# Two-layer trunk of sequence mixers, memory cross-attention and feed-forward blocks

A Trainium2 kernel in Tile, and a series of changes to it. Each change is traced through the code, then its result is given.

The kernel keeps the residual stream `x` in SBUF as eight slices of 128 features by 520 columns, 512 prompt tokens and 8 single-step samples. Projections go through `mm`, which takes weights and activations already split into high and low parts, issues three matmuls per contraction step and column half, and writes the two column halves into two PSUM banks of a `pa` tile. In `mixer0` the S5 branch builds its operators with VectorE, TensorE and ScalarE, passes the kernel taps through the DRAM tile `kd` into `TPt`, scans the chunk states and emits outputs in `s5_emit`, while `fill` runs the input projections of the second branch between these stages. Working tiles rotate through tagged pools, such as seven `sop` slots, three `pa` slots and two `pb` slots. Semaphores are generated from the tile accesses, and a tile waits for a slot of its tag to be released.

## The inputs

The reference program's inputs, by name, type and shape:

~~~text
x_prompt: float32 [1, 512, 1024]
x_sample: float32 [8, 1, 1024]
cache_mem_k: float32 [2, 8, 256, 4, 256]
cache_mem_v: float32 [2, 8, 256, 4, 256]
state_s5_re: float32 [1, 8, 32, 64]
state_s5_im: float32 [1, 8, 32, 64]
state_hgrn: float32 [1, 8, 4, 128, 128]
state_conf: float32 [1, 8, 30, 1024]
state_ffn: float32 [2, 8, 2, 2816]
mem_prompt: float32 [1, 256, 1024]
norm_gains: float32 [2, 7, 1024]
w_ab_in: float32 [1, 1024, 2560]
w_ab_out: float32 [1, 1024, 1024]
s5_lambda_re: float32 [1, 32, 64]
s5_lambda_im: float32 [1, 32, 64]
s5_b_re: float32 [1, 32, 64, 16]
s5_b_im: float32 [1, 32, 64, 16]
s5_c_re: float32 [1, 32, 16, 64]
s5_c_im: float32 [1, 32, 16, 64]
s5_d: float32 [1, 512]
s5_log_dt: float32 [1, 32]
s5_w_glu: float32 [1, 512, 512]
s5_b_glu: float32 [1, 512]
hg_lb_logits: float32 [1, 512]
hg_gnorm: float32 [1, 512]
w_conf_in: float32 [1, 1024, 2048]
conf_dw: float32 [1, 31, 1024]
conf_dw_b: float32 [1, 1024]
conf_ln_g: float32 [1, 1024]
conf_ln_b: float32 [1, 1024]
w_conf_out: float32 [1, 1024, 1024]
w_xq: float32 [2, 1024, 1024]
w_xk: float32 [2, 1024, 1024]
w_xv: float32 [2, 1024, 1024]
w_xo: float32 [2, 1024, 1024]
w_ffn_in: float32 [2, 1024, 5632]
ffn_dw: float32 [2, 3, 2816]
ffn_dw_b: float32 [2, 2816]
w_ffn_out: float32 [2, 2816, 1024]
~~~

## The kernel

This version passes the check below. Parts that the changes do not touch are left out, as marked.

~~~python
import math
from contextlib import ExitStack
import numpy as np
import concourse.bass as bass
import concourse.tile as tile
from concourse import mybir
F32 = mybir.dt.float32
F32R = mybir.dt.float32r
I32 = mybir.dt.int32
AF = mybir.ActivationFunctionType
ALU = mybir.AluOpType
AX = mybir.AxisListType
PSUM = bass.MemoryType.PSUM
DRAM = bass.MemoryType.DRAM
P = 128
D = 1024
KC = D // P
LP = 512
NB = 8
NT = LP + NB
HALVES = ((256, 0, 256), (512, 256, 264))
HMAX = 264
TAIL = 3
FTAIL = 5
VP = (4, 1, 1)
RQ = (0,)
RF = ()
RC = ()
CUT0 = (2, 1)
CUTC = (2, 1)
CUTQ = (0, 1)
CUTF = (2, 1)
GW = (10, 11, 12, 13, 14)
HGRN = (('t', 0), ('L', (0, 1, 2, 3)), 0, ('L', (0, 1, 2, 3)), ('s', 0), ('t', 1), ('q', 0), 1, ('L', (0, 1, 2, 3)), ('s', 1), 2, ('q', 1), ('L', (0, 1, 2, 3)), ('t', 2), ('s', 2), ('q', 2), ('L', (0, 1, 2, 3)), ('L', (0, 1, 2, 3)), ('M',), ('o', 0), ('t', 3), ('L', (0, 1, 2, 3)), ('s', 3), ('q', 3), ('K', 0), 3, ('V', 0), ('K', 1), ('K', 2), ('V', 1), ('o', 2), ('N', 0), ('N', 1), 4, ('K', 3), ('V', 2), 5, ('V', 3), ('N', 2), ('N', 3), ('R',))
MEMN = (-1, -1, -1, -1)
MEMG = ((0, 1, 2, 3), ())
CPAIR = (1, 3)
NE = "VG"
LG = ((0, 0, 0), (0, 0, 0), (0, 1, 1))
POOL_TAPS = {1: 31, 4: 31, 6: 15}
CSTEP = 13
FILL = (4, 7)
NSOP = 7
START = (0, (0, 2, 0), 1, (2, 2, 0), (4, 4, 0), 2, (0, 4, 1), (4, 4, 1))
CVP = (0, 1, 0, 1, 0, 1, 0, 1, 0, 1, 0, 1, 0, 0, 0, 1)
SAFTER = ((), (), (), (0, 1), (2, 3), (4,), (5,), (6,))
ATT = 'p0 p1 s7 t0 m0 p2 t1 b0 b1 v0 b2 b3 p3 t2 b4 b5 t3 b6 b7 f0 v1'
DIRECT1 = 4
POOL_X = (3, 6, 7)
NPART = 6
DEPTH = 2
NM = 256
XH = 4
NFF = 22
QUARTERS = ((0, 6), (6, 12), (12, 17), (17, 22))
CW = 31
EPS = 1e-6
NG = 32
# ... lines 59 to 62 left out
HH = 4
G_MIX_PRE, G_MIX_POST, G_X_PRE, G_X_POST, G_FFN_PRE, G_FFN_POST, G_MEM = range(7)
_col = [0]
def _cols(n):
    a = _col[0]
    _col[0] += n
    return a
PC_G = _cols(DEPTH * 7 * KC)
PC_D = _cols(4)
PC_BG = _cols(4)
PC_LB = _cols(4)
PC_GN = _cols(4)
PC_CW = _cols(CW * KC)
PC_CB = _cols(KC)
PC_LG = _cols(KC)
PC_LNB = _cols(KC)
PC_FW = _cols(DEPTH * 3 * NFF)
PC_FB = _cols(DEPTH * NFF)
NPAR = _col[0]
_col[0] = 0
S_LR, S_LI, S_DT = _cols(16), _cols(16), _cols(16)
S_BR, S_BI, S_CR, S_CI = _cols(256), _cols(256), _cols(256), _cols(256)
S_H0 = _cols(256)
NS5P = _col[0]
NCONST = 256 + 128 + 8 + 1 + 8 + 8 + 1
NSLAB = 21
def trunk(ctx, tc, I, O, dbg=None):
    nc = tc.nc
    V, A, G, T = nc.vector, nc.scalar, nc.gpsimd, nc.tensor
    const = ctx.enter_context(tc.tile_pool(name="const", bufs=1))
    xres = ctx.enter_context(tc.tile_pool(name="xres", bufs=1))
    slabs = ctx.enter_context(tc.tile_pool(name="slabs", bufs=NSLAB))
    wpool = ctx.enter_context(tc.tile_pool(name="wpool", bufs=3))
    small = ctx.enter_context(tc.tile_pool(name="small", bufs=4))
    psA = ctx.enter_context(tc.tile_pool(name="psA", bufs=3, space=PSUM))
    psB = ctx.enter_context(tc.tile_pool(name="psB", bufs=2, space=PSUM))
    def slab(name, dt=F32, n=NT):
        return slabs.tile([P, n], dt, tag="slab", name=name)
    def halves(t):
        return [t[:, c0:c0 + m] for _, c0, m in HALVES]
    def xslab(name, hv):
        return slabs.tile([P, HMAX], F32R, tag="xn", name=name, bufs=32)[:, :HALVES[hv][2]]
    def pa(name):
        return psA.tile([P, 1024], F32, tag="pa", name=name)
    def pb(name):
        return psB.tile([P, 512], F32, tag="pb", name=name)
    def act(out, in_, f, **kw):
        A.activation(out, in_, f, **kw)
    def preload(f, src):
        t = small.tile([P, 1], F32, tag="tab", name="tab", bufs=1)
        act(t, src[:, 0:1], f, scale=0.0, bias=eps)
    def tt(e, out, a, b, op):
        e.tensor_tensor(out, a, b, op=op)
    def stt(out, in0, s, in1, op0, op1):
        V.scalar_tensor_tensor(out, in0, s, in1, op0=op0, op1=op1)
    def ts(e, out, in0, s1, s2, op0, op1=None):
        if op1 is None:
            e.tensor_scalar(out, in0, s1, None, op0=op0)
        else:
            e.tensor_scalar(out, in0, s1, s2, op0=op0, op1=op1)
    MUL, ADD, SUB = ALU.mult, ALU.add, ALU.subtract
    def f32(t):
        return t.bitcast(F32)
    par = const.tile([P, NPAR], F32, name="par")
    cst = const.tile([P, NCONST], F32, name="cst")
# ... lines 128 to 135 left out
    xt = xres.tile([P, KC, NT], F32, name="x")
    x = [xt[:, c] for c in range(KC)]
    def gain(l, kind, c):
        a = PC_G + (l * 7 + kind) * KC + c
        return par[:, a:a + 1]
    def pcol(base, c):
        return par[:, base + c:base + c + 1]
    def raw_w(src, nk=KC, n=P):
        raw = wpool.tile([P, nk, n], F32, tag="wraw", name="wraw", bufs=3)
        nc.sync.dma_start(raw, src)
        return raw
    def load_w(src, lo_eng=None, nk=KC, n=P, pool=None):
        raw = wpool.tile([P, nk, n], F32, tag="wraw", name="wraw", bufs=3)
        nc.sync.dma_start(raw, src)
        hi, lo = [], []
        step = nk if pool else (nk + 1) // 2
        for k0 in range(0, nk, step):
            m = min(step, nk - k0)
            if pool:
                h, w = (pool.tile([P, m, n], F32R, tag=t, name=t, bufs=FTAIL) for t in ("twh", "twl"))
            else:
                h = wpool.tile([P, m, n], F32R, tag="whi", name="whi", bufs=6)
                w = wpool.tile([P, m, n], F32R, tag="wlo", name="wlo", bufs=6)
            act(h, raw[:, k0:k0 + m], AF.Copy)
            tt(lo_eng or V, w, raw[:, k0:k0 + m], f32(h), SUB)
            hi += [h[:, k] for k in range(m)]
            lo += [w[:, k] for k in range(m)]
        return hi, lo
    def mm(ps, w, acts, hvs=(0, 1), last=True, first=True):
        wh, wl = w
        n = len(acts)
        for k, (hi, lo) in enumerate(acts):
            for i, (a, b) in enumerate(((wh, hi), (wh, lo), (wl, hi))):
                for hv in hvs:
                    o, _, m = HALVES[hv]
                    T.matmul(ps[:, o:o + m], a[k], b[hv],
                             start=first and k == 0 and i == 0,
                             stop=last and k == n - 1 and i == 2)
        return ps[:, 256:256 + NT]
    def project_first(acts, ws, raw=(), nrm=None, cut=0):
        pss = [pa("pf") for _ in ws]
        if nrm is not None:
            nrm.gather()
        for part in (slice(0, 2), slice(2, None)):
            for hv in range(2):
                for k in range(len(acts)):
                    for ps, w in list(zip(pss, ws))[part]:
                        mm(ps, (w[0][k:k + 1], w[1][k:k + 1]), acts[k:k + 1], (hv,),
                           first=k == 0, last=k == len(acts) - 1)
                if nrm is not None and (part.start or 0, hv) == cut:
                    nrm.finish()
        out = [ps[:, 256:256 + NT] for ps in pss]
        for i in raw:
            t = slab("raw")
# ... lines 190 to 192 left out
    def column_sums(accs, hv, issued=None):
        m = HALVES[hv][2]
        b = pb("pcs")
        for i, a in enumerate(accs):
            ins = T.matmul(b[:, :m], ones, a, start=i == 0, stop=i == len(accs) - 1)
        if issued is not None:
            issued.append(ins.ins if hasattr(ins, "ins") else ins)
        return b[:, :m]
    def rstd(accs, n, hv, y, s_, issued=None):
        y, s_ = halves(y)[hv], halves(s_)[hv]
        rstd_of(column_sums(accs, hv, issued), n, y, s_)
# ... lines 204 to 209 left out
        def __init__(self, n, engines=(G,), direct=1):
            self.n, self.engines, self.direct = n, engines, direct
            self.i, self.accs = [0, 0], [{}, {}]
# ... lines 213 to 227 left out
        def parts(self, hv):
            return [halves(a)[hv] for a in self.accs[hv].values()]
# ... lines 230 to 238 left out
    def split(src, g, name, lo_eng=None):
        a, b = [half_split(halves(src)[hv], g, name, hv, lo_eng) for hv in range(2)]
        return [a[0], b[0]], [a[1], b[1]]
    class Norm:
        def __init__(self, l, kind):
            self.l, self.kind = l, kind
            self.xs = [([None, None], [None, None]) for _ in range(KC)]
            self.sum = Sum(KC, tuple({'V': V, 'G': G}[c] for c in NE), 0)
            self.sq = [None] * KC
        def piece(self, c, hv):
            hi, lo = half_split(halves(x[c])[hv], gain(self.l, self.kind, c), "xn", hv)
            self.xs[c][0][hv], self.xs[c][1][hv] = hi, lo
        def squares(self, c, hv):
            if self.sq[c] is None:
# ... lines 253 to 255 left out
        def gather(self):
            for hv in range(2):
                for c in range(KC):
                    self.squares(c, hv)
        def finish(self):
            self.r, s_ = slab("rstd"), slab("rs")
            for hv in range(2):
                rstd(self.sum.parts(hv), D, hv, self.r, s_)
    def out_proj(w_of, acts, l, kind, nxt, first=(), part=None, also={}):
        s = Sum(KC)
        part = part or {}
        ys = [part[n] if n in part else slab("y") for n in range(KC)]
        def load(n):
            if n in part:
                return load_w(w_of(n)[:, 4:8], nk=4)
            return load_w(w_of(n))
        def evac(n, ps, sq, y, sl):
            if n in part:
# ... lines 274 to 278 left out
        def inputs(n):
            return acts[4:8] if n in part else acts
        for n in range(KC - TAIL):
            ps = first[n] if n < len(first) else mm(pa("po"), load(n), inputs(n))
            sq = slab("sqy")
            evac(n, ps, sq, ys[n], slice(0, NT))
            s.add(sq)
            for f in also.get(n, ()):
                f()
        tail(range(KC - TAIL, KC), ys, s, load, inputs, evac, nxt)
    def tail(ns, ys, s, load, inputs, evac, nxt):
        ws = [load(n) for n in ns]
        sqs = [slab("sqy") for _ in ns]
        for hv in range(2):
            _, c0, m = HALVES[hv]
            for i, n in enumerate(ns):
                ps = mm(pa("pt"), ws[i], inputs(n), (hv,))
                evac(n, ps, sqs[i], ys[n], slice(c0, c0 + m))
                s.add(sqs[i], (hv,))
# ... lines 298 to 302 left out
    class Boundary:
# ... lines 304 to 307 left out
        def half(self, hv, ys, s):
# ... lines 309 to 317 left out
            r = self.rp[:, cs]
            last = [None]
            def ordered(f, *args):
                with tc.issue_after(last[0]) if last[0] is not None else ExitStack():
                    i = f(*args)
                last[0] = i.ins if hasattr(i, "ins") else i
            def scaled(c):
                ordered(V.scalar_tensor_tensor, ys[c][:, cs], ys[c][:, cs], self.gains[c], r, MUL, MUL)
            def added(c):
                ordered(lambda: V.tensor_tensor(x[c][:, cs], x[c][:, cs], ys[c][:, cs], op=ADD))
                self.follow(c, hv, cs)
# ... lines 329 to 347 left out
    def mixer0(nxt):
        nc.sync.dma_start(par[:, :PC_D], I["par"][:, :PC_D])
        wu = []
        def load_x(c, n, hv):
            _, c0, m = HALVES[hv]
            nc.sync.dma_start(xt[:, c:c + n, c0:c0 + m], I["xT"][:, c:c + n, c0:c0 + m])
        for step in START:
            if isinstance(step, int):
                wu.append(load_w(I["w_ab_in"][step]))
            else:
                load_x(*step)
        nc.sync.dma_start(cst, I["cst"])
        nc.sync.dma_start(par[:, PC_D:], I["par"][:, PC_D:])
        nrm = Norm(0, G_MIX_PRE)
        xs = nrm.xs
        for hv in range(2):
            for c in range(KC):
                nrm.piece(c, hv)
        def perm(ap):
            return ap.rearrange("p (s k) -> p k s", s=TS5)
        def nat(ap):
            return ap.rearrange("p (k s) -> p k s", s=TS5)
        ya = [None] * 4
        yb = [None] * 4
        with ExitStack() as es:
            s5 = es.enter_context(tc.tile_pool(name="s5", bufs=1))
            dram = es.enter_context(tc.tile_pool(name="s5d", bufs=1, space=DRAM))
            us = []
            ud = dram.tile([512, LP], F32, name="ud")
            uds = dram.tile([512, NB], F32, name="uds")
            yd = dram.tile([512, LP], F32, name="yd")
            yds = dram.tile([512, NB], F32, name="yds")
            kd = dram.tile([2, 16, 16, 256], F32, name="kd")
            def in_u(ps):
# ... lines 382 to 387 left out
                nc.sync.dma_start(uds[f0:f0 + P, :], u[:, LP:])
                us.append(u)
            sp = s5.tile([P, NS5P], F32, name="sp")
            nc.sync.dma_start(sp, I["s5p"])
            PW = s5.tile([P, 2, 9, 16], F32, name="PW")
            PA = s5.tile([P, 2, 9, 16], F32, name="PA")
            PR = s5.tile([P, 2, 16, 8], F32, name="PR")
            PO = s5.tile([P, 2, 16, 8], F32, name="PO")
            Ut = s5.tile([P, NG, U5], F32, name="U")
            BB = s5.tile([P, 2, 16, 16], F32, name="BB")
            pt_ = [s5.tile([P, 16], F32, name=f"pt{i}") for i in range(8)]
            cm1 = s5.tile([P, 4, 16], F32, name="cm1")
            cm2 = s5.tile([P, 4, 16], F32, name="cm2")
            def cmul(e, o_r, o_i, a_r, a_i, b_r, b_i, t1, t2):
                tt(e, t1, a_r, b_r, MUL)
                tt(e, t2, a_i, b_i, MUL)
                tt(e, o_r, t1, t2, SUB)
                tt(e, t1, a_r, b_i, MUL)
                tt(e, t2, a_i, b_r, MUL)
                tt(e, o_i, t1, t2, ADD)
# ... lines 408 to 413 left out
            ei_ = s5.tile([P, 16], I32, name="expi")
# ... lines 415 to 427 left out
            def s5_powers():
# ... lines 429 to 472 left out
                def v(o):
                    return sp[:, o:o + 256].rearrange("p (j c) -> p j c", c=16)
                b1 = s5.tile([P, 16, 16], F32, tag="sop", name="b1", bufs=NSOP)
                b2 = s5.tile([P, 16, 16], F32, tag="sop", name="b2", bufs=NSOP)
# ... lines 477 to 485 left out
            def sop(shape, name):
                return s5.tile(shape, F32, tag="sop", name=name, bufs=NSOP)
# ... lines 488 to 491 left out
            def s5_ops(hf):
                js = slice(hf * 8, hf * 8 + 8)
                X = [sop([P, 8, 16, 8], f"X{i}") for i in range(2)]
                full = [P, 8, 16, 8]
                pr = [PR[:, i, js, :][:, :, None, :].to_broadcast(full) for i in range(2)]
                bb = [BB[:, i, js, :][:, :, :, None].to_broadcast(full) for i in range(2)]
                t = sop([P, 8, 16, 8], "tX")
                tt(V, X[0], pr[0], bb[0], MUL)
                tt(V, t, pr[1], bb[1], MUL)
                tt(V, X[0], X[0], t, SUB)
                tt(V, X[1], pr[0], bb[1], MUL)
                tt(V, t, pr[1], bb[0], MUL)
                tt(V, X[1], X[1], t, ADD)
                M = [sop([P, 8, P], f"M{i}") for i in range(2)]
                for i in range(2):
                    ps = pa("pM")
                    for j in range(8):
                        T.transpose(ps[:, j * P:(j + 1) * P], X[i][:, j].rearrange("p c s -> p (c s)"), ident)
                    act(M[i].rearrange("p j n -> p (j n)"), ps, AF.Copy)
                pk = pa("pK")
                for j in range(8):
                    for g2 in range(2):
                        gp = slice(g2 * 64, g2 * 64 + 64)
                        o = g2 * 512 + j * 16
                        for i in range(2):
                            T.matmul(pk[:, o:o + 16], X[i][gp, j].rearrange("p c s -> p (c s)"),
                                     (c_r, c_n)[i][gp, hf * 8 + j], start=i == 0, stop=i == 1)
                KT = s5.tile([P, 256], F32, tag="KT", name="KT", bufs=1)
                act(KT.rearrange("p (j g c) -> p g j c", g=2, c=16),
                    pk.rearrange("p (g n) -> p g n", g=2)[:, :, :128].rearrange("p g (j c) -> p g j c", c=16), AF.Copy)
                nc.scalar.dma_start(kd[hf, :, 0:8, :], KT)
                return M
            def s5_zero():
                z = slab("kz")
                G.memset(z[:112, :256], 0.0)
                for hf in range(2):
                    nc.sync.dma_start(kd[hf, :, 8:15, :], z[:112, :256])
            def s5_toeplitz(hf):
                for q in range(2):
                    raw = sop([P, 4, 256], "kts")
                    k0 = kd[hf]
                    src = bass.AP(k0.tensor, k0.offset + q * 1024, [[4096, 16], [256, 8], [1, 1024]])
                    nc.sync.dma_start(raw.rearrange("p t n -> p (t n)"), src)
                    act(TPt[hf][:, :, :, q * 4:q * 4 + 4], raw.rearrange("p t (g c) -> p g c t", c=16), AF.Copy)
            def s5_E(hf):
                js = slice(hf * 8, hf * 8 + 8)
                full = [P, 8, 16, 8]
                po = [PO[:, i, js, :][:, :, None, :].to_broadcast(full) for i in range(2)]
                cr, cn = (c[:, js][:, :, :, None].to_broadcast(full) for c in (c_r, c_n))
                E = [sop(full, f"E{i}") for i in range(2)]
                t = sop(full, "tE")
                tt(V, E[0], cr, po[0], MUL)
                tt(V, t, cn, po[1], MUL)
                tt(V, E[0], E[0], t, ADD)
                tt(V, E[1], cn, po[0], MUL)
                tt(V, t, cr, po[1], MUL)
                tt(V, E[1], E[1], t, SUB)
                return E
            Us = {}
            def s5_u(hf):
                gs = slice(hf * 16, hf * 16 + 16)
                rows = slice(hf * 256, hf * 256 + 256)
                nc.sync.dma_start(Ut[:, gs, NB:NB + NK5],
                                  ud[rows].rearrange("(g c) (s k) -> (c s) g k", c=16, s=TS5))
                samp = uds[rows].rearrange("(g c) b -> c g b", c=16)
                nc.sync.dma_start(Ut[7:P:8, gs, 0:NB], samp)
                nc.sync.dma_start(Ut[0:P:8, gs, NB + NK5:U5], samp)
                for g in range(16):
                    Us[hf, g] = Ut[:, hf * 16 + g]
            W = s5.tile([P, 2, 8, 128], F32, name="W")
            Ws = s5.tile([P, 2, 16, NB], F32, name="Ws")
            def s5_inputs(hf, M):
                for i in range(2):
                    ps = pa("pS")
                    pv = ps.rearrange("p (b n) -> p b n", b=2)[:, :, :4 * H5].rearrange(
                        "p b (j n) -> p b j n", n=H5)
                    for j in range(8):
                        for g2 in range(2):
                            T.matmul(pv[g2 * 64:g2 * 64 + 64, j // 4, j % 4, :],
                                     M[i][:, j, g2 * 64:g2 * 64 + 64], Us[hf, 2 * j + g2][:, 0:H5],
                                     start=True, stop=True)
                    for b in range(2):
                        j0 = hf * 8 + b * 4
                        dst = W[:, i].rearrange("p q (j b) -> p j b q", b=8)[:, j0:j0 + 4]
                        src = pv[:, b, :, NB:].rearrange("p j (b q) -> p j b q", q=8)
                        if i:
                            V.tensor_copy(dst, src)
                        else:
                            act(dst, src, AF.Copy)
                        act(Ws[:, i, j0:j0 + 4, :], pv[:, b, :, 0:NB], AF.Copy)
            def s5_scan():
                Wv = W.rearrange("p i q (j b) -> p i q j b", b=8)
                f4 = [P, 2, 16, 8]
                f3 = [P, 16, 8]
                a8r = PA[:, 0, 1, :]
                a8i = PA[:, 1, 1, :]
                nai = s5.tile([P, 16], F32, name="nai")
                ts(V, nai, a8i, -1.0, None, MUL)
                t1 = s5.tile([P, 2, 16, 8], F32, name="t1")
                t2 = s5.tile([P, 2, 16, 8], F32, name="t2")
                for q in range(1, 8):
                    hp = Wv[:, :, q - 1]
                    tt(V, t1, hp, a8r[:, None, :, None].to_broadcast(f4), MUL)
                    tt(V, t2[:, 0], hp[:, 1], nai[:, :, None].to_broadcast(f3), MUL)
                    tt(V, t2[:, 1], hp[:, 0], a8i[:, :, None].to_broadcast(f3), MUL)
                    tt(V, t1, t1, Wv[:, :, q], ADD)
                    tt(V, Wv[:, :, q], t1, t2, ADD)
                B = s5.tile([P, 2, 9, 16], F32, name="Bs")
                G.memset(B[:, :, 0, :], 0.0)
                V.tensor_copy(B[:, :, 1, :], Wv[:, :, 7, :, 0])
                b8r, b8i = PA[:, 0, 8, :], PA[:, 1, 8, :]
                nbi = s5.tile([P, 16], F32, name="nbi")
                ts(V, nbi, b8i, -1.0, None, MUL)
                for b in range(1, 8):
                    hp = B[:, :, b, :]
                    tt(V, t1[:, :, :, 0], hp, b8r[:, None, :].to_broadcast([P, 2, 16]), MUL)
                    tt(V, t2[:, 0, :, 0], hp[:, 1], nbi, MUL)
                    tt(V, t2[:, 1, :, 0], hp[:, 0], b8i, MUL)
                    tt(V, t1[:, :, :, 0], t1[:, :, :, 0], Wv[:, :, 7, :, b], ADD)
                    tt(V, B[:, :, b + 1, :], t1[:, :, :, 0], t2[:, :, :, 0], ADD)
                nc.sync.dma_start(O["p_s5"], B[:, :, 8, :])
                f7 = [P, 7, 8, 8]
                Hsts = []
                for hf in range(2):
                    js = slice(hf * 8, hf * 8 + 8)
                    Hs = sop([P, 2, 8, H5], "Hs")
                    Hv = Hs[:, :, :, :NK5].rearrange("p i j (b q) -> p i q j b", q=8)
                    Bv = [B[:, i, 0:8, js].rearrange("p b j -> p j b")[:, None].to_broadcast(f7) for i in range(2)]
                    Pv = [PA[:, i, 1:8, js][:, :, :, None].to_broadcast(f7) for i in range(2)]
                    h0 = sp[:, S_H0:S_H0 + 256].rearrange("p (i j b) -> p i j b", i=2, b=NB)[:, :, js, :]
                    act(Hs[:, :, :, NK5:], h0, AF.Copy)
                    for i in range(2):
                        act(Hv[:, i, 0], B[:, i, 0:8, js].rearrange("p b j -> p j b"), AF.Copy)
                        m = sop([P, 2, 7, 8, 8], f"m{i}")
                        tt(V, m[:, 0], Pv[0], Bv[i], MUL)
                        tt(V, m[:, 1], Pv[1], Bv[1 - i], MUL)
                        tt(V, m[:, 0], m[:, 0], m[:, 1], ADD if i else SUB)
                        tt(V, Hv[:, i, 1:8], m[:, 0], Wv[:, i, 0:7, js], ADD)
                    Hsts.append(Hs)
                return Hsts, t1, t2
            def s5_state(t1, t2):
                h0 = sp[:, S_H0:S_H0 + 256].rearrange("p (i j b) -> p i j b", i=2, b=NB)
                a1 = [PW[:, i, 1, :][:, :, None].to_broadcast([P, 16, 8]) for i in range(2)]
                sh = s5.tile([P, 2, 16, NB], F32, name="shs")
                cmul(V, sh[:, 0], sh[:, 1], h0[:, 0], h0[:, 1], a1[0], a1[1], t1[:, 0], t1[:, 1])
                tt(V, sh, sh, Ws, ADD)
                nc.sync.dma_start(O["s_s5"], sh)
            def s5_emit(hf, Hs, E):
                Y = sop([P, 16, H5], "Y")
                for gq in range(2):
                    ps = pa("pY")
                    pv = ps.rearrange("p (b n) -> p b n", b=2)[:, :, :4 * H5].rearrange(
                        "p b (g n) -> p b g n", n=H5)
                    for g4 in range(4):
                        j = gq * 4 + g4
                        for i in range(2):
                            for g2 in range(2):
                                gp = slice(g2 * 64, g2 * 64 + 64)
                                T.matmul(pv[:, g2, g4, :], E[i][gp, j].rearrange("p c t -> p (c t)"),
                                         Hs[gp, i, j, :], start=i == 0, stop=False)
                        for g2 in range(2):
                            g = 2 * j + g2
                            T.matmul(pv[:, g2, g4, :], TPt[hf][:, g].rearrange("p c t -> p (c t)"), Us[hf, g][:, NB:U5],
                                     start=False, stop=True)
                    for b in range(2):
                        act(Y[:, gq * 8 + b:gq * 8 + 8:2, :], pv[:, b], AF.Copy)
                rows = slice(hf * 256, hf * 256 + 256)
                nc.sync.dma_start(yd[rows].rearrange("(g c) (t k) -> (c t) g k", c=16, t=TS5), Y[:, :, 0:NK5])
                nc.sync.dma_start(yds[rows].rearrange("(g c) b -> c g b", c=16), Y[7:P:8, :, NK5:H5])
            zs = []
            def s5_out(c):
                y = sop([P, NT], "y5")
                u = us[c]
                nc.sync.dma_start(y[:, :LP], yd[c * P:(c + 1) * P, :])
# ... lines 666 to 669 left out
                act(u, u, AF.Gelu_apprx_tanh)
                zs.append(u)
            zsp = []
            def s5_split(z):
                t = s5.tile([P, 2, NT], F32R, tag="sop", name="zsp", bufs=NSOP)
                act(t[:, 0], z, AF.Copy)
                tt(V, t[:, 1], z, f32(t[:, 0]), SUB)
                zsp.append((halves(t[:, 0]), halves(t[:, 1])))
            def s5_glu(n):
                ps = mm(pa("pg"), load_w(I["w_glu"][n], nk=4), zsp)
                g = zs[n]
                act(ps, ps, AF.Sigmoid, bias=pcol(PC_BG, n))
                tt(V, g, g, ps, MUL)
                ya[n] = [], []
                for hv in range(2):
# ... lines 685 to 690 left out
                    if hv:
                        tt(V, lo[:, 256:], g[:, LP:], f32(hi[:, 256:]), SUB)
                    ya[n][0].append(hi)
                    ya[n][1].append(lo)
            lbt = const.tile([P, 4, 4], F32, name="lbt")
            def lower_bound():
# ... lines 697 to 701 left out
                V.reciprocal(m_, e_)
                tt(V, e_, e_, m_, MUL)
                tt(V, lb, e_, e_, SUB)
                ts(V, om, lb, -1.0, 1.0, MUL, ADD)
            hz = {}
            def block(h, i):
                ps = mm(pa("ph"), load_w(I["w_ab_in"][4 + 4 * i + h], G if 4 * h + i in GW else V), xs)
                z = slab(("hq", "hf", "hv", "hg")[i])
                tt(V, z, ps, r, MUL)
                if i == 0:
                    act(z, z, AF.Silu)
                elif i != 2:
                    act(z, z, AF.Sigmoid)
                if i == 1:
                    ts(G, z, z, lbt[:, 3, h:h + 1], lbt[:, 2, h:h + 1], MUL, ADD)
                hz.setdefault(h, {})[i] = z
            todo = [(h, i) for h in range(HH) for i in range(4)]
            def fill(n):
                for _ in range(n):
                    block(*todo.pop(0))
            s5_zero()
            G.memset(Ut[:, :, 0:NB], 0.0)
            G.memset(Ut[:, :, NB + NK5:U5], 0.0)
            ts(G, sp[:, S_CI:S_CI + 256], sp[:, S_CI:S_CI + 256], -1.0, None, MUL)
            pu = project_first(xs, wu, (), nrm, CUT0)
            r = nrm.r
            for n in range(3):
                in_u(pu[n])
            s5_powers()
            lower_bound()
            in_u(mm(pa("pu"), load_w(I["w_ab_in"][3]), xs))
            fill(FILL[0])
            s5_u(0)
            s5_u(1)
            M = []
            for hf in range(2):
                M.append(s5_ops(hf))
                fill(1)
            for hf in range(2):
                s5_inputs(hf, M[hf])
                s5_toeplitz(hf)
            E = [s5_E(hf) for hf in range(2)]
            fill(FILL[1])
            Hsts, t1, t2 = s5_scan()
            for hf in range(2):
                s5_emit(hf, Hsts[hf], E[hf])
            s5_state(t1, t2)
            fill(len(todo))
            for c in range(4):
                s5_out(c)
            for z in zs:
                s5_split(z)
            for n in range(4):
                s5_glu(n)
        with ExitStack() as es:
            hg = es.enter_context(tc.tile_pool(name="hg", bufs=1))
            mk = hg.tile([P, 4, P], I32, name="mk")
            nc.sync.dma_start(mk, I["hmask"])
            def hslab(name):
                return hg.tile([P, LP], F32, tag="hsl", name=name, bufs=14)
            def ch(c):
                return slice(c * P, (c + 1) * P)
            def v4(t):
                return t.rearrange("p (c n) -> p c n", c=4)
            S0, k, vt, Q, att, F, S, ft = {}, {}, {}, {}, {}, {}, {}, {}
            def prepare(h):
                q, f, v, og = (hz[h][i] for i in range(4))
                S0[h] = hg.tile([P, NB, P], F32, tag="S0", name="S0", bufs=2)
                nc.sync.dma_start(S0[h], I["hgS"][:, h])
                k[h] = hg.tile([P, NT], F32, tag="hk", name="hk", bufs=4)
                ts(G, k[h], f, -1.0, 1.0, MUL, ADD)
                pt = pb("pvt")
                for c in range(4):
                    T.transpose(pt[:, ch(c)], v[:, ch(c)], ident)
# ... lines 776 to 781 left out
                ft[h] = hg.tile([P, 512], F32, tag="F", name="F", bufs=4)
                ps = pb("pat")
                scores(h, ps, q)
                tt(V, v4(att[h]), v4(ps), ident[:, None, :].to_broadcast([P, 4, P]), MUL)
            def scores(h, ps, qq):
                for c in range(4):
                    T.matmul(ps[:, ch(c)], k[h][:, ch(c)], qq[:, ch(c)], start=True, stop=True)
            sv = {}
            def s_turn(h):
                q, f, v, og = (hz[h][i] for i in range(4))
                pst = pb("pst")
                T.transpose(pst[0:NB, 0:P], v[:, LP:NT], ident)
                T.transpose(pst[0:NB, P:2 * P], k[h][:, LP:NT], ident)
                vs = hg.tile([NB, 2, P], F32, tag="vs", name="vs", bufs=2)
                act(vs.rearrange("b i n -> b (i n)"), pst[0:NB, 0:2 * P], AF.Copy)
                vd = hg.tile([NB, NB, P], F32, tag="vd", name="vd", bufs=1)
# ... lines 798 to 800 left out
            def s_state(h):
                f, (vs, vd) = hz[h][1], sv[h]
                pv = pa("pvs")
                for j in range(2):
                    T.matmul(pv[:, j * 512:j * 512 + 512], vs[:, 1], vd[:, 4 * j:4 * j + 4, :],
# ... lines 806 to 810 left out
            def s_query(h):
                if h % 2 == 0:
                    sv["pq"] = pa("phs")
                o = 32 * (h % 2)
                for j in range(2):
                    T.matmul(sv["pq"][o:o + 32, j * 512:j * 512 + 512], hz[h][0][:, NT - 32:NT],
                             S0[h][:, 4 * j:4 * j + 4, :], start=True, stop=True, tile_position=(0, o))
                if h % 2 == 0:
                    return
                m = hg.tile([64, NB, P], F32, tag="vd", name="qd", bufs=1)
                tt(V, m, sv["pq"][0:64].rearrange("p (b n) -> p b n", b=NB),
                   qmask[0:64, :, None].to_broadcast([64, NB, P]), MUL)
                os_ = hg.tile([64, P], F32, tag="vs", name="os", bufs=2)
                V.tensor_reduce(os_, m.rearrange("p b n -> p n b"), axis=AX.X, op=ADD)
                sv["os"] = os_
            def s_out(h):
                pst = pb("pst")
                T.transpose(pst[:, 0:64], sv["os"], ident[0:64, 0:64])
                for i in range(2):
                    act(hz[h + i][0][:, LP:], pst[:, 32 * i + 24:32 * i + 32], AF.Copy)
            def levels(hs):
                fo = 0
                far = {}
                for lev in range(7):
                    hh = 1 << lev
                    nb = LP // (2 * hh)
                    for i, h in enumerate(hs):
                        if lev < 3:
                            ps = pb("pat")
                            scores(h, ps, Q[h])
                        elif lev == 3:
                            if i % 2 == 0:
                                pfar = pa("pfar")
                            far[h] = ps = pfar[:, i % 2 * 512:i % 2 * 512 + 512]
                            scores(h, ps, Q[h])
# ... lines 846 to 864 left out
                    fo += nb
                    yield
            St = {}
            def state(h):
                pt = pb("pkt")
                for c in range(4):
                    T.transpose(pt[:, ch(c)], k[h][:, ch(c)], ident)
                kt = hslab("kt")
                act(kt, pt, AF.Copy)
                pkv = pb("pkv")
                for c in range(4):
                    T.matmul(pkv[:, ch(c)], kt[:, ch(c)], vt[h][:, ch(c)], start=True, stop=True)
                S = hslab("hS")
# ... lines 878 to 882 left out
            def values(h):
                S = St[h]
                po = pb("pho")
                for c in range(4):
                    T.matmul(po[:, ch(c)], vt[h][:, ch(c)], att[h][:, ch(c)], start=True, stop=c == 0)
# ... lines 888 to 895 left out
            def normed(h):
                o, sq = hz[h][0], St[h]
                rp, rs = slab("rstd"), slab("rs")
                ps = pa("pcs")
                for hv in range(2):
                    oo, _, m = HALVES[hv]
                    T.matmul(ps[:, oo:oo + m], ones, halves(sq)[hv], start=True, stop=True)
                rstd_of(ps[:, 256:256 + NT], P, rp, rs)
                tt(V, o, o, rp, MUL)
                yb[h] = split(o, None, "yb")
            part = {}
            def partial(n):
                ps = mm(pa("pp"), load_w(I["w_ab_out"][n, :, 0:4], nk=4), ya)
                part[n] = hg.tile([P, NT], F32, tag="part", name="part", bufs=NPART)
                act(part[n], ps, AF.Copy)
# ... lines 911 to 914 left out
            for step in HGRN:
                if isinstance(step, int):
                    partial(step)
                elif step[0] == "L":
                    if step[1] not in runs:
                        runs[step[1]] = levels(step[1])
                    next(runs[step[1]])
                elif step[0] == "M":
                    mts, acc = mem_norm()
# ... lines 924 to 928 left out
            mem, also = [], {}
            for i, n in enumerate(MEMN):
                f = lambda i=i: mem_piece(0, i, mts[i], mem)
                if n < 0:
                    f()
                else:
                    also.setdefault(n, []).append(f)
            out_proj(lambda n: I["w_ab_out"][n], ya + yb, 0, G_MIX_POST, nxt, part=part, also=also)
            return mem
    def mixer1(bd, nxt, kvp, hs, mem):
        nrm, xs = bd.nrm, bd.nrm.xs
        l = 1
        with ExitStack() as es:
            cf = es.enter_context(tc.tile_pool(name="cf", bufs=1))
            cw = par[:, PC_CW:PC_CW + CW * KC].rearrange("p (c j) -> p c j", j=CW)
            us, cs = [], [None] * KC
            def gate(n, pg, pu):
# ... lines 946 to 951 left out
                nc.sync.dma_start(O["s_conf"][:, n, CW - 2, :], u[:, LP:])
                us.append(u)
            def tap(n, d):
                return cw[:, n, CW - 1 - d:CW - d]
            def conv(n):
                u, np_ = us[n], POOL_TAPS.get(n, 0)
                c = cs[n] = cf.tile([P, NT], F32, tag="cc", name="cc", bufs=KC)
# ... lines 959 to 967 left out
                for d in range(cut + 1, CW):
                    t = cf.tile([P, LP], F32, tag="ct", name="ct", bufs=3)
                    act(t[:, d:], u[:, 0:LP - d], AF.Copy, scale=tap(n, d))
                    tt(G, c[:, d:LP], c[:, d:LP], t[:, d:], ADD)
                if cut:
                    pc = pb("pcv")
                    act(pc, u[:, :LP], AF.Identity, scale=tap(n, 0), bias=pcol(PC_CB, n))
                    yield
                    for d in range(2, cut):
                        stt(pc[:, d:], u[:, 0:LP - d], tap(n, d), pc[:, d:], MUL, ADD)
                        yield
                    if np_:
                        stt(pc[:, 1:], u[:, 0:LP - 1], tap(n, 1), pc[:, 1:], MUL, ADD)
                        tt(V, c[:, :LP], c[:, :LP], pc, ADD)
                    else:
                        stt(c[:, 1:LP], u[:, 0:LP - 1], tap(n, 1), pc[:, 1:], MUL, ADD)
                        act(c[:, 0:1], pc[:, 0:1], AF.Copy)
                    yield
            def chain(ns):
                for n in ns:
                    yield from conv(n)
# ... lines 989 to 1011 left out
            def v_part():
                with tc.issue_after(last[-1]) if last else ExitStack():
                    next(vp)
# ... lines 1015 to 1044 left out
    def mem_load(i):
        mt = slab("mt", n=512)
        nc.sync.dma_start(mt.rearrange("p (c n) -> p c n", c=2), I["memT"][:, 2 * i:2 * i + 2, :])
        return mt
# ... lines 1049 to 1058 left out
    def mem_rstd(acc):
# ... lines 1060 to 1065 left out
        ms = const.tile([P, NM], F32, name="mrs")
        V.scalar_tensor_tensor(ms, s_, 1.5, y, op0=SUB, op1=MUL, reverse0=True)
        mrs.append(ms)
    def mem_piece(l, i, mt, out, pool=None):
# ... lines 1070 to 1072 left out
        if l == 1:
            m = pool.tile([P, 2 * NM], F32, tag=f"mem{i}", name="mem").rearrange("p (j n) -> p j n", j=2)
# ... lines 1075 to 1089 left out
    def memory_k(l, m, kvp):
        Kh, Kl = (kvp.tile([P, KC, NM], F32R, tag=t, name=t) for t in ("Kh", "Kl"))
# ... lines 1092 to 1115 left out
    def memory_v(l, m, kvp, out):
        out += [kvp.tile([P, 2, D], F32R, tag=t, name=t) for t in ("Vh", "Vl")]
# ... lines 1118 to 1144 left out
    def attention(bd, l, kv, ap, nxt, spare=None):
# ... lines 1146 to 1149 left out
        def own(i):
            return (spare or ap).tile([P, 2 * NM], F32, tag=f"mem{i}", name=f"own{i}")
        qms = [t[:, j * NM:(j + 1) * NM] for t in (own(0), own(1)) for j in range(2)]
        qt = ap.tile([P, KC, NB], F32, name="qt")
# ... lines 1154 to 1165 left out
        def s_scores(n):
# ... lines 1167 to 1172 left out
            for bq in range(2):
                ck = ap.tile([P, 4, NM], F32, tag="ck", name="ck", bufs=2)
# ... lines 1175 to 1179 left out
        def s_softmax():
            ps = pss[0][:, :NM]
            st = small.tile([P, 4], F32, tag="sst", name="sst")
            V.tensor_reduce(st[:, 0:1], ps, axis=AX.X, op=ALU.max)
            ts(V, st[:, 1:2], st[:, 0:1], -1.0 / 16, None, MUL)
            p = ap.tile([P, NM], F32, tag="sp", name="sp")
# ... lines 1186 to 1205 left out
        def s_values(b, pms, pso):
            for mt_ in range(2):
                if CVP[2 * b + mt_]:
                    cv = ap.tile([P, D], F32, tag="ck", name="cv", bufs=2)
                else:
                    cv = wpool.tile([P, D], F32, tag="wraw", name="cv", bufs=3)
# ... lines 1212 to 1216 left out
        def s_finish(pso):
            o = ap.tile([P, NM], F32, tag="sp", name="so")
# ... lines 1219 to 1228 left out
        def p_scores(lt):
# ... lines 1230 to 1237 left out
            st = small.tile([P, 16], F32, tag="pst", name="pst")
            V.tensor_reduce(st[:, 0:4], ps.rearrange("p (h m) -> p h m", h=XH), axis=AX.X, op=ALU.max)
            ts(V, st[:, 4:8], st[:, 0:4], -1.0 / 16, None, MUL)
            p = ap.tile([P, XH, NM], F32, tag="pp", name="pp", bufs=2)
# ... lines 1242 to 1283 left out
        PT = [[ap.tile([P, 8, 256], F32R, tag=f"PT{i}", name=f"PT{i}") for i in range(2)] for _ in range(2)]
# ... lines 1285 to 1303 left out
    def conv_history(pool, hs):
        cw = par[:, PC_CW:PC_CW + CW * KC].rearrange("p (c j) -> p c j", j=CW)
        for c in (slice(0, 4), slice(4, 8)):
            hist = pool.tile([P, 4, CW - 1, NB], F32, tag="chist", name="chist")
# ... lines 1308 to 1311 left out
    def ffn(bd, l, groups, extra, nxt, also=None):
        nrm, xs = bd.nrm, bd.nrm.xs
        with ExitStack() as es:
            fp = es.enter_context(tc.tile_pool(name="ffn", bufs=1))
            st = fp.tile([P, 2, NFF, NB], F32, name="fst")
            nc.sync.dma_start(st, I["stf"][:, l])
            nc.sync.dma_start(O["s_ffn0"][:, l], st[:, 1])
            hist = fp.tile([P, NFF, NB], F32, name="fhist")
            h2 = fp.tile([P, NFF, NB], F32, name="fh2")
# ... lines 1321 to 1325 left out
            ftail = fp.tile([P, NFF, 10], F32, name="ftail")
# ... lines 1327 to 1329 left out
            def branch(f, pa_, pb_):
# ... lines 1331 to 1341 left out
                hi = fp.tile([P, NT], F32R, tag="h", name="hhi", bufs=extra)
                lo = fp.tile([P, NT], F32R, tag="h", name="hlo", bufs=extra)
# ... lines 1344 to 1370 left out
                def evac(n, ps, sq, y, sl):
                    tt(V, y[:, sl], y[:, sl], ps[:, sl], ADD)
                    act(sq[:, sl], y[:, sl], AF.Square)
# ... lines 1374 to 1380 left out
    def q_loads(l):
        return [lambda n=n: load_w(I["w_xq"][l, n], G if LG[1][n] else V) for n in range(3)]
    def ffn_loads(l):
        return [lambda n=n, e=e: load_w(I["w_ffn_in"][l, n], G if e else V) for n, e in zip((0, NFF, 1), LG[2])]
    def gains(l, kind):
        return [gain(l, kind, n) for n in range(KC)]
# ... lines 1387 to 1389 left out
    with tc.tile_pool(name="kv0", bufs=1) as kvp, tc.tile_pool(name="attn0", bufs=1) as ap:
# ... lines 1391 to 1395 left out
    with tc.tile_pool(name="chs", bufs=1) as hp:
        chs = hp.tile([P, KC, NB], F32, name="chs")
        mem = []
        def ahead(pool):
            conv_history(pool, chs)
            mem.extend(mem_split(1, hp))
# ... lines 1402 to 1404 left out
        with tc.tile_pool(name="kv1", bufs=1) as kvp:
            kv = mixer1(b3, b4, kvp, chs, mem)
            with tc.tile_pool(name="attn1", bufs=1) as ap:
                attention(b4, 1, kv, ap, b5, hp)
    ffn(b5, 1, QUARTERS, 15, Boundary(gains(1, G_FFN_POST)))
def _blocks(w):
    k, n = w.shape
    return np.ascontiguousarray(w.reshape(k // P, P, n // P, P).transpose(2, 1, 0, 3))
def _pack(a):
    return a.reshape(-1, P).T
# ... lines 1415 to 1426 left out
    def gp(a):
        return a.reshape((16, P) + a.shape[2:])
    lr, li = gp(f["s5_lambda_re"][0]).T, gp(f["s5_lambda_im"][0]).T
    ldt = gp(np.broadcast_to(f["s5_log_dt"][0][:, None], (NG, 64))).T
    def bp(a):
        return gp(a).transpose(1, 0, 2).reshape(P, 256)
    cr, ci = f["s5_c_re"][0].transpose(0, 2, 1), f["s5_c_im"][0].transpose(0, 2, 1)
    def hp(a):
        return gp(a.transpose(1, 2, 0)).transpose(1, 0, 2).reshape(P, P)
# ... lines 1436 to 1468 left out
_OUTS = {
# ... lines 1470 to 1474 left out
def _build(nc, arrays, dbg=None):
    I = {k: nc.dram_tensor(k, v.shape, mybir.dt.from_np(v.dtype), kind="ExternalInput").ap()
         for k, v in arrays.items()}
    O = {k: nc.dram_tensor("o_" + k, s, F32, kind="ExternalOutput").ap() for k, s in _OUTS.items()}
# ... lines 1479 to 1506 left out
~~~

## The check

Each version is built for the chip and then run in the instruction-level simulator with its race detector on. The run must end, and the outputs must be finite and agree with the reference within bounds. A version can fail by a data race (a PSUM bank conflict among them), a semaphore race, a deadlock, NaN or inf, wrong values, a read of memory that it has not written, or a refusal by the build. The simulator fills memory that was never written with NaN and refuses most reads of bytes that still belong to an earlier tile. Tile gives a tile its slot at its first write; tiles of one tag take their slots in the order in which the code first writes them, while other ready work may be reordered; a deadlock over slots is found when the kernel is built.

## Change 1, to the kernel above

~~~diff
--- before.py
+++ after.py
@@ -30,7 +30,7 @@
 CUTC = (2, 1)
 CUTQ = (0, 1)
 CUTF = (2, 1)
-GW = (10, 11, 12, 13, 14)
+GW = ()
 HGRN = (('t', 0), ('L', (0, 1, 2, 3)), 0, ('L', (0, 1, 2, 3)), ('s', 0), ('t', 1), ('q', 0), 1, ('L', (0, 1, 2, 3)), ('s', 1), 2, ('q', 1), ('L', (0, 1, 2, 3)), ('t', 2), ('s', 2), ('q', 2), ('L', (0, 1, 2, 3)), ('L', (0, 1, 2, 3)), ('M',), ('o', 0), ('t', 3), ('L', (0, 1, 2, 3)), ('s', 3), ('q', 3), ('K', 0), 3, ('V', 0), ('K', 1), ('K', 2), ('V', 1), ('o', 2), ('N', 0), ('N', 1), 4, ('K', 3), ('V', 2), 5, ('V', 3), ('N', 2), ('N', 3), ('R',))
 MEMN = (-1, -1, -1, -1)
 MEMG = ((0, 1, 2, 3), ())
@@ -39,7 +39,7 @@
 LG = ((0, 0, 0), (0, 0, 0), (0, 1, 1))
 POOL_TAPS = {1: 31, 4: 31, 6: 15}
 CSTEP = 13
-FILL = (4, 7)
+FILL = (4, 4, 4)
 NSOP = 7
 START = (0, (0, 2, 0), 1, (2, 2, 0), (4, 4, 0), 2, (0, 4, 1), (4, 4, 1))
 CVP = (0, 1, 0, 1, 0, 1, 0, 1, 0, 1, 0, 1, 0, 0, 0, 1)
@@ -636,7 +636,7 @@
                 cmul(V, sh[:, 0], sh[:, 1], h0[:, 0], h0[:, 1], a1[0], a1[1], t1[:, 0], t1[:, 1])
                 tt(V, sh, sh, Ws, ADD)
                 nc.sync.dma_start(O["s_s5"], sh)
-            def s5_emit(hf, Hs, E):
+            def s5_emit(hf, Hs, E, other):
                 Y = sop([P, 16, H5], "Y")
                 for gq in range(2):
                     ps = pa("pY")
@@ -653,6 +653,8 @@
                             g = 2 * j + g2
                             T.matmul(pv[:, g2, g4, :], TPt[hf][:, g].rearrange("p c t -> p (c t)"), Us[hf, g][:, NB:U5],
                                      start=False, stop=True)
+                        for _ in range(FILL[2] // 2):
+                            next(other)
                     for b in range(2):
                         act(Y[:, gq * 8 + b:gq * 8 + 8:2, :], pv[:, b], AF.Copy)
                 rows = slice(hf * 256, hf * 256 + 256)
@@ -705,9 +707,16 @@
                 ts(V, om, lb, -1.0, 1.0, MUL, ADD)
             hz = {}
             def block(h, i):
-                ps = mm(pa("ph"), load_w(I["w_ab_in"][4 + 4 * i + h], G if 4 * h + i in GW else V), xs)
+                for _ in steps(h, i):
+                    pass
+            def steps(h, i):
+                (wh, wl), ps = load_w(I["w_ab_in"][4 + 4 * i + h], G if 4 * h + i in GW else V), pa("ph")
+                for k, a in enumerate(xs):
+                    mm(ps, ([wh[k]], [wl[k]]), [a], first=k == 0, last=k == KC - 1)
+                    if k < KC - 1:
+                        yield
                 z = slab(("hq", "hf", "hv", "hg")[i])
-                tt(V, z, ps, r, MUL)
+                tt(V, z, ps[:, :NT], r, MUL)
                 if i == 0:
                     act(z, z, AF.Silu)
                 elif i != 2:
@@ -715,6 +724,7 @@
                 if i == 1:
                     ts(G, z, z, lbt[:, 3, h:h + 1], lbt[:, 2, h:h + 1], MUL, ADD)
                 hz.setdefault(h, {})[i] = z
+                yield
             todo = [(h, i) for h in range(HH) for i in range(4)]
             def fill(n):
                 for _ in range(n):
@@ -739,12 +749,14 @@
                 fill(1)
             for hf in range(2):
                 s5_inputs(hf, M[hf])
-                s5_toeplitz(hf)
             E = [s5_E(hf) for hf in range(2)]
             fill(FILL[1])
             Hsts, t1, t2 = s5_scan()
             for hf in range(2):
-                s5_emit(hf, Hsts[hf], E[hf])
+                s5_toeplitz(hf)
+            mixed = (s for h, i in [todo.pop(0) for _ in range(FILL[2])] for s in steps(h, i))
+            for hf in range(2):
+                s5_emit(hf, Hsts[hf], E[hf], mixed)
             s5_state(t1, t2)
             fill(len(todo))
             for c in range(4):
~~~

The change runs four input-projection blocks one contraction step at a time between the matmuls of `s5_emit`, moves `s5_toeplitz` after `s5_scan`, and empties `GW`. Two things are to be checked: whether the `sop` slots suffice for the `kts` tiles while both `E` pairs and both `Hs` are live, and whether the columns of `ps` that `steps` reads into `z` are those `mm` writes.

At `s5_toeplitz` the tag `sop` has `NSOP = 7` slots. The two `E` pairs take four and the two `Hs` tiles take two, all live until `s5_emit`. Each `raw = sop([P, 4, 256], "kts")` is read by one `act` into `TPt[hf]`, which needs no further `sop` tile. The four `kts` tiles therefore pass in turn through the seventh slot, and `Y` follows them. This place holds.

`steps` runs `mm` on `pa("ph")`, a tile of 1024 columns. `mm` writes `ps[:, o:o + m]` with `HALVES = ((256, 0, 256), (512, 256, 264))`, which is columns 256 to 511 and 512 to 775, and returns `ps[:, 256:256 + NT]`. `steps` drops that result and reads `ps[:, :NT]`, columns 0 to 519. No matmul of the block writes columns 0 to 255, so the multiply into `z` reads PSUM that the tile never received. The first `block` of `fill(FILL[0])` already does this. A chip would be harmed too, because token `j` stands in column `j + 256`.

Verdict: it reads memory that it has not written, or goes out of bounds.

Result: the version read memory that it had not written, or went out of bounds.

~~~text
RuntimeError: Attempt to read data for psum tensor ph_661 (id: 7) accessed memory that's partially uninitialized
~~~

## Change 2, to the kernel above

~~~diff
--- before.py
+++ after.py
@@ -39,7 +39,7 @@
 LG = ((0, 0, 0), (0, 0, 0), (0, 1, 1))
 POOL_TAPS = {1: 31, 4: 31, 6: 15}
 CSTEP = 13
-FILL = (4, 7)
+FILL = (4, 9)
 NSOP = 7
 START = (0, (0, 2, 0), 1, (2, 2, 0), (4, 4, 0), 2, (0, 4, 1), (4, 4, 1))
 CVP = (0, 1, 0, 1, 0, 1, 0, 1, 0, 1, 0, 1, 0, 0, 0, 1)
@@ -508,17 +508,16 @@
                     for j in range(8):
                         T.transpose(ps[:, j * P:(j + 1) * P], X[i][:, j].rearrange("p c s -> p (c s)"), ident)
                     act(M[i].rearrange("p j n -> p (j n)"), ps, AF.Copy)
-                pk = pa("pK")
+                pk = pb("pK")
                 for j in range(8):
                     for g2 in range(2):
                         gp = slice(g2 * 64, g2 * 64 + 64)
-                        o = g2 * 512 + j * 16
+                        o = j * 32 + g2 * 16
                         for i in range(2):
                             T.matmul(pk[:, o:o + 16], X[i][gp, j].rearrange("p c s -> p (c s)"),
                                      (c_r, c_n)[i][gp, hf * 8 + j], start=i == 0, stop=i == 1)
                 KT = s5.tile([P, 256], F32, tag="KT", name="KT", bufs=1)
-                act(KT.rearrange("p (j g c) -> p g j c", g=2, c=16),
-                    pk.rearrange("p (g n) -> p g n", g=2)[:, :, :128].rearrange("p g (j c) -> p g j c", c=16), AF.Copy)
+                act(KT, pk[:, :256], AF.Copy)
                 nc.scalar.dma_start(kd[hf, :, 0:8, :], KT)
                 return M
             def s5_zero():
@@ -733,10 +732,7 @@
             fill(FILL[0])
             s5_u(0)
             s5_u(1)
-            M = []
-            for hf in range(2):
-                M.append(s5_ops(hf))
-                fill(1)
+            M = [s5_ops(hf) for hf in range(2)]
             for hf in range(2):
                 s5_inputs(hf, M[hf])
                 s5_toeplitz(hf)
~~~

The change moves `pk` to a `pb` tile with columns ordered by `j` then `g2`, copies it to `KT` in one contiguous read, and shifts two blocks into the later fill. Two things are to be checked: whether the matmuls of both `g2` halves may share one PSUM bank of `pk`, and whether `pk[:, :256]` holds the column order `KT` had.

`pk = pb("pK")` has 512 fp32 columns, 2 KiB, which is one PSUM bank. For `j = 0` the loop issues two matmuls whose operands lie on partitions 0 to 63, into columns 0 to 15, then two on partitions 64 to 127, into columns 16 to 31. Each writes all 128 partitions of that bank. The Trainium skill's page "TensorE: Matmul & The Clock Gate" says that matmuls in distinct row groups run concurrently, and the Trainium skill's page "PSUM — Partial Sum Buffer" says that different row tiles cannot access one bank at the same time and that software must synchronise them. Between the last matmul of `g2 = 0` and the first of `g2 = 1` stands only issue order on the PE queue, no wait. The two writes of `pk` race, and at 16 columns a chip reports the collision as an error.

The offsets `j * 32 + g2 * 16`, each 16 columns wide, fill columns 0 to 255 without a gap, in the `(j g c)` order of `KT`. That place holds, but the race comes before the copy.

Verdict: it fails with a data race.

Result: the version failed with a data race.

~~~text
PsumBankConflict: PSUM bank conflict (core 0): PE WRITE(pK_936) and the earlier PE WRITE(pK_936) both use PSUM bank 6, partitions 0-31, and nothing orders them: the earlier instruction is PE instruction #406 and engine PE is only synchronized with PE instructions through #340. PSUM collision: two Tensor Engine matmuls from different row tiles (stationary operands at SBUF partitions 0 and 64, tiling mode 64x128) write the same PSUM bank quadrant (partitions 0-127 and 0-127) without ordering. The PE array runs different row tiles of one tiling mode concurrently; on trn2 this is NRT error 1004 (PSUM_COLLISION) at 4 or more fp32 columns per matmul and silently wrong sums at 1-2 columns. Order the two with a semaphore wait, or put them on different banks. (neuron-cc's scheduler fences such pairs, in a pass concourse does not run; Tile serializes the accesses to each PSUM bank.)
[cut]
~~~

## Change 3, to the kernel above

~~~diff
--- before.py
+++ after.py
@@ -39,7 +39,7 @@
 LG = ((0, 0, 0), (0, 0, 0), (0, 1, 1))
 POOL_TAPS = {1: 31, 4: 31, 6: 15}
 CSTEP = 13
-FILL = (4, 7)
+FILL = (4, 9)
 NSOP = 7
 START = (0, (0, 2, 0), 1, (2, 2, 0), (4, 4, 0), 2, (0, 4, 1), (4, 4, 1))
 CVP = (0, 1, 0, 1, 0, 1, 0, 1, 0, 1, 0, 1, 0, 0, 0, 1)
@@ -512,7 +512,7 @@
                 for j in range(8):
                     for g2 in range(2):
                         gp = slice(g2 * 64, g2 * 64 + 64)
-                        o = g2 * 512 + j * 16
+                        o = j * 32 + g2 * 16
                         for i in range(2):
                             T.matmul(pk[:, o:o + 16], X[i][gp, j].rearrange("p c s -> p (c s)"),
                                      (c_r, c_n)[i][gp, hf * 8 + j], start=i == 0, stop=i == 1)
@@ -733,10 +733,7 @@
             fill(FILL[0])
             s5_u(0)
             s5_u(1)
-            M = []
-            for hf in range(2):
-                M.append(s5_ops(hf))
-                fill(1)
+            M = [s5_ops(hf) for hf in range(2)]
             for hf in range(2):
                 s5_inputs(hf, M[hf])
                 s5_toeplitz(hf)
~~~

The change gives the `pk` matmuls the offset `j * 32 + g2 * 16`, keeps the copy into `KT`, and shifts the block after each of the two `s5_ops` calls into the later fill. Two things are to be checked: whether each accumulation group in `pk` keeps its partial sum beside its neighbours, and whether the columns the `KT` copy reads are those the matmuls write.

`pk` is a `pa` tile of 1024 fp32 columns, two banks of 512. The largest offset is 7 * 32 + 16 = 240, so every group lies in the first bank. A group is two matmuls, `i` 0 and 1, on 16 columns of its own, and it ends before the next `start` is issued, so the flags alone would spare a finished sum. The operands `X[i][gp, j]`, however, start at partition 0 for `g2 = 0` and at 64 for `g2 = 1`, two row tiles of the array. The Trainium skill's page "PSUM — Partial Sum Buffer" makes software keep different row tiles from accessing one bank at the same time. No wait stands between the second and third matmul of `j = 0`, both writing 128 partitions of that bank, so they race.

The `KT` copy takes `[:, :, :128]` of each 512-column half, columns 0 to 127 and 512 to 639, while the matmuls write 0 to 255. Columns 512 to 639 are never written, a second fault. It is met later, because the copy follows all 32 matmuls and the race is at the third.

Verdict: it fails with a data race.

Result: the version failed with a data race.

~~~text
PsumBankConflict: PSUM bank conflict (core 0): PE WRITE(pK_936) and the earlier PE WRITE(pK_936) both use PSUM bank 4, partitions 0-31, and nothing orders them: the earlier instruction is PE instruction #406 and engine PE is only synchronized with PE instructions through #388. PSUM collision: two Tensor Engine matmuls from different row tiles (stationary operands at SBUF partitions 0 and 64, tiling mode 64x128) write the same PSUM bank quadrant (partitions 0-127 and 0-127) without ordering. The PE array runs different row tiles of one tiling mode concurrently; on trn2 this is NRT error 1004 (PSUM_COLLISION) at 4 or more fp32 columns per matmul and silently wrong sums at 1-2 columns. Order the two with a semaphore wait, or put them on different banks. (neuron-cc's scheduler fences such pairs, in a pass concourse does not run; Tile serializes the accesses to each PSUM bank.)
[cut]
~~~

## Change 4, to the kernel above

~~~diff
--- before.py
+++ after.py
@@ -39,7 +39,7 @@
 LG = ((0, 0, 0), (0, 0, 0), (0, 1, 1))
 POOL_TAPS = {1: 31, 4: 31, 6: 15}
 CSTEP = 13
-FILL = (4, 7)
+FILL = (4, 9)
 NSOP = 7
 START = (0, (0, 2, 0), 1, (2, 2, 0), (4, 4, 0), 2, (0, 4, 1), (4, 4, 1))
 CVP = (0, 1, 0, 1, 0, 1, 0, 1, 0, 1, 0, 1, 0, 0, 0, 1)
@@ -517,8 +517,7 @@
                             T.matmul(pk[:, o:o + 16], X[i][gp, j].rearrange("p c s -> p (c s)"),
                                      (c_r, c_n)[i][gp, hf * 8 + j], start=i == 0, stop=i == 1)
                 KT = s5.tile([P, 256], F32, tag="KT", name="KT", bufs=1)
-                act(KT.rearrange("p (j g c) -> p g j c", g=2, c=16),
-                    pk.rearrange("p (g n) -> p g n", g=2)[:, :, :128].rearrange("p g (j c) -> p g j c", c=16), AF.Copy)
+                act(KT, pk[:, :256], AF.Copy)
                 nc.scalar.dma_start(kd[hf, :, 0:8, :], KT)
                 return M
             def s5_zero():
@@ -733,10 +732,7 @@
             fill(FILL[0])
             s5_u(0)
             s5_u(1)
-            M = []
-            for hf in range(2):
-                M.append(s5_ops(hf))
-                fill(1)
+            M = [s5_ops(hf) for hf in range(2)]
             for hf in range(2):
                 s5_inputs(hf, M[hf])
                 s5_toeplitz(hf)
~~~

The change copies `pk[:, :256]` straight into `KT`, keeps the matmul offsets, and shifts the block after each of the two `s5_ops` calls into the later fill. Two things are to be checked: whether the columns of `pk` that the copy reads are those the matmuls write, in the order `KT` needs, and whether the second `s5_ops` gets its `sop` slots with no `fill(1)` before it.

The matmuls write `pk[:, o:o + 16]` with `o = g2 * 512 + j * 16`. For `g2 = 0` and `j` 0 to 7 that is columns 0 to 127, and for `g2 = 1` columns 512 to 639, each half in a bank of its own. `act(KT, pk[:, :256], AF.Copy)` reads columns 0 to 255. Columns 128 to 255 are written by no matmul of this `pk`, so the copy in the first `s5_ops` reads PSUM that the tile never received. The order is wrong as well: `KT` needs `(j g c)`, with the two `g2` blocks of one `j` side by side, yet the copy takes `(j c)` of `g2 = 0` alone and leaves out the 128 columns of `g2 = 1`. A chip would put wrong taps into `kd`.

For the second `s5_ops`, the `M` pair of `hf = 0` is live, two slots. `X[0]`, `X[1]`, `t` and the new `M` pair need five more, which makes `NSOP = 7`. `fill` runs `block`, whose tiles carry slab, weight and `pa` tags, so it never held a `sop` slot. This place holds.

Verdict: it reads memory that it has not written, or goes out of bounds.

Result: the version read memory that it had not written, or went out of bounds.

~~~text
RuntimeError: Attempt to read data for psum tensor pK_936 (id: 13) accessed memory that's partially uninitialized
~~~
